# A change to a kernel

A Trainium2 kernel in Tile. Each change is traced through the code before it is run; then its result is given, and at the end why.

## The inputs

From the reference program:

~~~python
D_MODEL = 1024
BATCH = 1
SEQ = 512
DEPTH = 2
CHUNK = 64
N_MIXERS = 2
N_SB_LAYERS = (DEPTH + 1) // 2
N_RG_LAYERS = DEPTH // 2
SB_HEADS = 16
SB_HEAD_DIM = D_MODEL // SB_HEADS
Q_BLOCK = 128
RG_WIDTH = D_MODEL
RG_BLOCKS = 16
RG_BLOCK_DIM = RG_WIDTH // RG_BLOCKS
RG_CONV = 4
RG_C = 8.0
D_FF = 4 * D_MODEL
EPS = 1e-6
kernel_name = 'hybrid_stickbreak_rglru_encoder'
_drawn_inputs = setup_inputs
def setup_inputs(seed: int = 0) -> dict:
    key = jax.random.key(seed)
    ks = jax.random.split(key, 20)
    f32 = jnp.float32
    res_scale = (2.0 * DEPTH) ** -0.5
    x = jax.random.normal(ks[0], (BATCH, SEQ, D_MODEL), f32)
    norm_mix = 1.0 + 0.02 * jax.random.normal(ks[1], (DEPTH, D_MODEL), f32)
    norm_mlp = 1.0 + 0.02 * jax.random.normal(ks[2], (DEPTH, D_MODEL), f32)
    mlp_w1 = jax.random.normal(ks[3], (DEPTH, D_MODEL, D_FF), f32) * D_MODEL ** -0.5
    mlp_w2 = jax.random.normal(ks[4], (DEPTH, D_FF, D_MODEL), f32) * (D_FF ** -0.5 * res_scale)
    sb_w_qkv = jax.random.normal(ks[5], (N_SB_LAYERS, D_MODEL, 3 * D_MODEL), f32) * D_MODEL ** -0.5
    sb_w_o = jax.random.normal(ks[6], (N_SB_LAYERS, D_MODEL, D_MODEL), f32) * (D_MODEL ** -0.5 * res_scale)
    rg_w_in = jax.random.normal(ks[7], (N_RG_LAYERS, D_MODEL, 2 * RG_WIDTH), f32) * D_MODEL ** -0.5
    rg_conv_w = jax.random.normal(ks[8], (N_RG_LAYERS, RG_CONV, RG_WIDTH), f32) * RG_CONV ** -0.5
    rg_conv_b = 0.01 * jax.random.normal(ks[9], (N_RG_LAYERS, RG_WIDTH), f32)
    rg_w_a = jax.random.normal(ks[10], (N_RG_LAYERS, RG_BLOCKS, RG_BLOCK_DIM, RG_BLOCK_DIM), f32) * RG_BLOCK_DIM ** -0.5
    rg_b_a = 0.01 * jax.random.normal(ks[11], (N_RG_LAYERS, RG_WIDTH), f32)
    rg_w_x = jax.random.normal(ks[12], (N_RG_LAYERS, RG_BLOCKS, RG_BLOCK_DIM, RG_BLOCK_DIM), f32) * RG_BLOCK_DIM ** -0.5
    rg_b_x = 0.01 * jax.random.normal(ks[13], (N_RG_LAYERS, RG_WIDTH), f32)
    u = jax.random.uniform(ks[14], (N_RG_LAYERS, RG_WIDTH), f32, 0.9, 0.999)
    s = u ** (1.0 / RG_C)
    rg_lambda = jnp.log(s) - jnp.log1p(-s)
    rg_w_o = jax.random.normal(ks[15], (N_RG_LAYERS, RG_WIDTH, D_MODEL), f32) * (RG_WIDTH ** -0.5 * res_scale)
    norm_final = 1.0 + 0.02 * jax.random.normal(ks[16], (D_MODEL,), f32)
    return {'x': x, 'norm_mix': norm_mix, 'norm_mlp': norm_mlp, 'mlp_w1': mlp_w1, 'mlp_w2': mlp_w2,
            'sb_w_qkv': sb_w_qkv, 'sb_w_o': sb_w_o, 'rg_w_in': rg_w_in, 'rg_conv_w': rg_conv_w,
            'rg_conv_b': rg_conv_b, 'rg_w_a': rg_w_a, 'rg_b_a': rg_b_a, 'rg_w_x': rg_w_x,
            'rg_b_x': rg_b_x, 'rg_lambda': rg_lambda, 'rg_w_o': rg_w_o, 'norm_final': norm_final}
def setup_inputs(seed=0):
    import zlib
    import numpy as np
    out = dict(_drawn_inputs(seed))
    spreads = {}
    factors = {'norm_mix': 4.687,
     'norm_mlp': 3.514,
     'rg_conv_b': 13.136,
     'rg_b_a': 64.0,
     'rg_b_x': 51.19,
     'norm_final': 8.1}
    for name, (base, spread) in spreads.items():
        noise = np.random.default_rng([zlib.crc32(name.encode()), seed]).standard_normal(out[name].shape)
        drawn = base * np.exp(spread * noise) if base else spread * noise
        out[name] = __import__('jax').numpy.asarray(drawn.astype(out[name].dtype))
    for name, factor in factors.items():
        out[name] = (out[name] * factor).astype(out[name].dtype)
    return out
~~~

## The kernel

This version passes the check below. Parts that the changes do not touch are left out, as marked.

~~~python
from contextlib import ExitStack, nullcontext
from itertools import chain, count, islice
import numpy as np
import concourse.bass as bass
import concourse.tile as tile
from concourse import mybir
from concourse.masks import make_identity
from concourse._compat import with_exitstack
F32 = mybir.dt.float32
F32R = mybir.dt.float32r
AF = mybir.ActivationFunctionType
ALU = mybir.AluOpType
PSUM = bass.MemoryType.PSUM
P = 128
S = 512
D = 1024
C = D // P
DFF = 4096
H = 16
HD = 64
EPS = 1e-6
RG_C = 8.0
SCALE = HD ** -0.5
ASIDE, FRONT = 16, 64
START = [
# ... lines 26 to 29 left out
WARM = 10
CUT = 2
PACE = 23.7
SCORE0, SCORES = 12, 19
VAL0, VALS = 35, 21
HOLD = 3
LESS = 4
SUMS = 6
BROAD = 10
ORDER = """
# ... lines 40 to 48 left out
EARLY = 5
@with_exitstack
def hybrid_encoder(
    ctx: ExitStack,
    tc: tile.TileContext,
    xT: bass.AP,
    cols: bass.AP,
    w_qk: bass.AP,
    w_v: bass.AP,
# ... lines 58 to 66 left out
):
    nc = tc.nc
    V, A, G, PE = nc.vector, nc.scalar, nc.gpsimd, nc.tensor
    const = ctx.enter_context(tc.tile_pool(name="const", bufs=1))
    wpool = ctx.enter_context(tc.tile_pool(name="wpool", bufs=4))
    work = ctx.enter_context(tc.tile_pool(name="work", bufs=2))
    psum = ctx.enter_context(tc.tile_pool(name="psum", bufs=2, space=PSUM))
    TAGS = ("acc", "acc", "t", "t", "o", "o")
    turn = [0]
    def bank(tag=None):
        if tag is None:
            tag = TAGS[turn[0] % len(TAGS)]
            turn[0] += 1
        return psum.tile([P, S], F32, tag=tag, name=f"ps_{tag}")
    def f(ap):
        return ap.bitcast(F32)
    colt = const.tile([P, cols.shape[1]], F32, tag="colt", name="colt")
    def col(name):
        o, n = COLS[name]
        return colt[:, o : o + n]
    ones = const.tile([P, P], F32, tag="ones", name="ones")
    V.memset(ones, 1.0)
    ident = const.tile([P, P], F32, tag="ident", name="ident")
    make_identity(nc, ident)
    eps_t = const.tile([P, 1], F32, tag="eps", name="eps_t")
    V.memset(eps_t, EPS)
    x_t = const.tile([P, 2 * C * S + 3 * FRONT], F32R, tag="xg", name="xg")
    class Chunks:
        def __init__(self, i):
            self.start, self.down = FRONT + i * (C * S + 2 * FRONT), (0, 0)
        def __getitem__(self, at):
            p, c, cols = at
            a = self.start + c * S - self.down[bool(c or cols.start)]
            return x_t[p, a : a + S][:, cols]
    xgh, xgl = Chunks(0), Chunks(1)
    def x_down(*down):
        xgh.down = xgl.down = down
    bh = const.tile([P, C, S], F32R, tag="bh", name="bh")
    bl = const.tile([P, C, S], F32R, tag="bl", name="bl")
    def halves(gname, c, xc):
        g = col(gname)[:, c : c + 1]
        A.activation(xgh[:, c, :], xc, AF.Identity, scale=g)
        return V.scalar_tensor_tensor(
            xgl[:, c, :], xc, g, f(xgh[:, c, :]), ALU.mult, ALU.subtract
        )
    def inv_rms(ps):
        r = work.tile([P, S], F32, tag="r", name="r")
        A.activation(r, ps, AF.Sqrt, bias=eps_t, scale=1.0 / D)
        V.reciprocal(r, r)
        return r
    class Squares:
        def __init__(self):
            self.acc = work.tile([P, S], F32, tag="ssq", name="ssq", bufs=1)
            self.begun = False
        def chunk(self, c, xc, last=None, pool=None, e=V):
            if not self.begun:
                self.begun = True
                A.activation(self.acc, xc, AF.Square)
            else:
                sq = (pool or work).tile([P, S], F32, tag="sq", name="sq")
                A.activation(sq, xc, AF.Square)
                with tc.issue_after(last.ins) if last else nullcontext():
                    self.last = e.tensor_tensor(self.acc, self.acc, sq, ALU.add)
        def inv_rms(self):
            ps = bank("z")
            PE.matmul(ps, ones, self.acc, start=True, stop=True)
            return inv_rms(ps)
        def inv_squares(self, ps):
            for t in range(S // P):
                PE.matmul(
                    ps[:, t : t + 1], self.acc[:, t * P : (t + 1) * P], ones[:, 0:1],
                    start=True, stop=True,
                )
            n = S // P
            rr = work.tile([P, 2 * n], F32, tag="rr", name="rr", bufs=1)
            V.tensor_scalar(rr[:, :n], ps[:, :n], 1.0 / D, EPS, ALU.mult, ALU.add)
            V.reciprocal(rr[:, :n], rr[:, :n])
            V.tensor_scalar(rr[:, n:], rr[:, :n], -1.0, None, ALU.mult)
            return rr
    def slab_parts(src, cuts):
        raw = wpool.tile([P, C, P], F32, tag="raw", name="raw", bufs=3)
        wh = wpool.tile([P, C, P], F32R, tag="wh", name="wh")
        wl = wpool.tile([P, C, P], F32R, tag="wl", name="wl")
        def fetch(i, queue=nc.sync):
            k = slice(*cuts[i : i + 2])
            queue.dma_start(out=raw[:, k, :], in_=src[:, k, :])
        def part(i, high=A.copy, low=True):
            k = slice(*cuts[i : i + 2])
            if high:
                high(wh[:, k, :], raw[:, k, :])
            if high == V.tensor_copy or not low:
                return
            V.tensor_tensor(wl[:, k, :], raw[:, k, :], f(wh[:, k, :]), ALU.subtract)
        return wh, wl, fetch, part
# ... lines 161 to 163 left out
    def slab(src, cut=1, ks=range(C)):
        raws = rawpools[next(loads) % len(rawpools)]
        raw = raws.tile([P, C, P], F32, tag="raw", name="raw", bufs=3 if raws is wpool else 1)
# ... lines 167 to 169 left out
        wh = pool.tile([P, C, P], F32R, tag="wh", name="wh")
        wl = pool.tile([P, C, P], F32R, tag="wl", name="wl")
# ... lines 172 to 177 left out
    def three(ps, ah, al, wh, wl, start, stop):
        PE.matmul(ps, wh, ah, start=start, stop=False)
        PE.matmul(ps, wl, ah, start=False, stop=False)
        PE.matmul(ps, wh, al, start=False, stop=stop)
    def dense(src, ah, al, tag=None, halves=None, ks=range(C), ps=None):
        wh, wl = halves or slab(src, ks=ks)
        ps = bank(tag) if ps is None else ps
        for k in ks:
            three(ps, ah[:, k, :], al[:, k, :], wh[:, k, :], wl[:, k, :], k == ks[0], k == ks[-1])
        return ps
    def beside(ws, ah, al, pss, at, ks=range(C)):
        for i, k in enumerate(ks):
            if i in at:
                at[i]()
            for ps, (wh, wl) in zip(pss, ws):
                three(ps, ah[:, k, :], al[:, k, :], wh[:, k, :], wl[:, k, :], i == 0, i == C - 1)
    ctx.enter_context(tc.manual_schedule(engines={mybir.EngineType.PE}))
    lams = {
        n: const.tile([P, C], F32, tag=f"lam_{n}", name=n)
# ... lines 197 to 224 left out
    NB = S // P
    PAIRS = H // 2
    half = [slice(0, HD), slice(HD, P)]
    so, early = {}, {}
    home = ctx.enter_context(tc.tile_pool(name="home", bufs=1))
    HOMES = (*(("keep", 4),) * 4, *(("w3", 3),) * 3, ("osum", 1))
    def home_tile(tag, n, name):
        return home.tile([P, S], F32, tag=tag, name=name, bufs=n)
    with ExitStack() as actx:
        hp = actx.enter_context(tc.tile_pool(name="hp", bufs=2))
        sp = actx.enter_context(tc.tile_pool(name="sp", bufs=1))
        later = sp.tile([P, S], F32, tag="later", name="later")
# ... lines 237 to 242 left out
        for i in range(3):
            sc = sp.tile([P, S + 1], F32, tag=f"scan{i}", name=f"scan{i}")
# ... lines 245 to 247 left out
        for i in range(2):
            both = []
            for nm in ("h", "l"):
                t = sp.tile([P, 2 * P], F32R, tag=f"last{nm}{i}", name=f"last{nm}{i}")
# ... lines 252 to 256 left out
        def stacked(tag, parts):
            both = []
            for j in range(2):
                t = hp.tile([P, S], F32R, tag=f"{tag}{j}", name=f"{tag}{j}")
                for a, part in zip(half, parts):
                    nc.sync.dma_start(out=f(t[a, :]), in_=f(part[half[j], :]))
                both.append(t)
            return both
        def parted(x, tag):
            xh = hp.tile([P, S], F32R, tag=f"{tag}h", name=f"{tag}h", bufs=1)
            xl = hp.tile([P, S], F32R, tag=f"{tag}l", name=f"{tag}l", bufs=1)
            A.copy(xh, x)
            V.tensor_tensor(xl, x, f(xh), ALU.subtract)
            return xh, xl
        def q_halves(pair, ps):
            q[pair] = stacked("q", parted(ps, "x"))
        def first_halves(pq, pk):
            qh, ql = parted(pq, "x")
            h = hp.tile([P, S], F32R, tag="th", name="th", bufs=3)
            l = hp.tile([P, S], F32R, tag="tl", name="tl", bufs=3)
            A.copy(h, pk)
            V.tensor_tensor(l, pk, f(h), ALU.subtract)
            q[0], kh[0], kl[0] = (
                [hp.tile([P, S], F32R, tag=f"{tag}{j}", name=f"{tag}{j}") for j in range(2)]
                for tag in ("q", "kh", "kl")
            )
            for moves in (((q, 0, qh), (kh, 0, h), (kh, 1, h)), ((q, 1, ql), (kl, 0, l), (kl, 1, l))):
                for j in range(2):
                    for to, i, part in moves:
                        nc.sync.dma_start(out=f(to[0][j][half[i], :]), in_=f(part[half[j], :]))
        def k_halves(pair, ps):
            ks = hp.tile([P, S], F32, tag="ks", name="ks", bufs=1)
            V.tensor_tensor(ks, ps, norm["r"], ALU.mult)
            h, l = parted(ks, "x")
            kh[pair] = stacked("kh", (h, h))
            kl[pair] = stacked("kl", (l, l))
        def xg_step(ps, k, wh, wl):
            three(ps, xgh[:, k, :], xgl[:, k, :], wh[:, k, :], wl[:, k, :], k == 0, k == C - 1)
        def qk_steps(i, pair, then, halves=None, tag="acc"):
            if halves is None:
                with tc.issue_after(norm["copy"].ins):
                    halves = slab(w_qk[i, pair], CUT)
            wh, wl = halves
            ps = bank(tag)
            for k in range(C):
                xg_step(ps, k, wh, wl)
                if k == C - 1:
                    then(pair, ps)
                yield
        warm = bank("z")
        for _ in range(WARM):
            PE.matmul(warm[:, :P], ones, ones, start=True, stop=True)
        x_down(48, 48)
        xcs = [home_tile(tag, n, "x0") for tag, n in HOMES]
        parts = [slab_parts(w_qk[i, 0], (0, 2, 4, 6, 8)) for i in range(2)]
        parts += [slab_parts(w, (0, 4, 8)) for w in (w_qk[0, 1], w_qk[1, 1], w_v[0, 0], w_v[0, 1])]
        first = [bank("acc") for _ in range(2)]
        sums = work.tile([P, S], F32, tag="ssq", name="ssq", bufs=1)
        odd = hp.tile([P, S], F32, tag="ks", name="odd", bufs=1)
        sqs = [sums, odd, *(sc[:, :S] for sc in scans)]
        sqs += [work.tile([P, S], F32, tag=tag, name="sq") for tag in ("sq", "sq", "r")]
        others = {getattr(mybir.EngineType, e) for e in ("Activation", "DVE", "Pool", "SP")}
        with tc.manual_schedule(engines=others):
            for i in range(2):
                for j in range(2):
                    parts[j][2](i, A)
            nc.sync.dma_start(out=colt, in_=cols)
            A.activation(work.tile([P, 1], F32, tag="rt", name="early"), eps_t, AF.Sqrt)
            for c in range(C):
                nc.sync.dma_start(out=xcs[c], in_=xT[:, c, :])
                if c in (3, 5):
                    for j in range(2):
                        parts[j][2](c // 2 + 1)
            for j in range(2, 6):
                for i in range(2):
                    parts[j][2](i)
            parts[0][3](0, V.tensor_copy)
            for kind, c in START:
                if kind == "x":
                    halves("mix0", c, xcs[c])
                elif (kind, c) == ("q", 0):
                    parts[0][3](c, None)
                elif kind != "s":
                    parts["qknm".index(kind)][3](c)
                else:
                    A.activation(sqs[c], xcs[c], AF.Square)
                    for i in {1: (), 2: (1, 2)}.get(c, (c,) * bool(c)):
                        V.tensor_tensor(sums, sums, sqs[i], ALU.add)
            for k in range(C):
                for n, (low, y) in enumerate(((0, xgh), (0, xgl), (1, xgh))):
                    for i in range(2):
                        PE.matmul(
                            first[i], parts[i][low][:, k, :], y[:, k, :], start=k == n == 0,
                            stop=k == C - 1 and n == 2,
                        )
            first_halves(*first)
        def inverse():
            pc = bank("z")
            for t in range(NB):
                PE.matmul(
                    pc[:, t : t + 1], sums[:, t * P : (t + 1) * P], ones[:, 0:1],
                    start=True, stop=True,
                )
            rc, rp, rn = (work.tile([P, NB], F32, tag=n, name=n, bufs=1) for n in ("rc", "rp", "rn"))
            diag = work.tile([P, S], F32, tag="sq", name="diag")
# ... lines 362 to 371 left out
            pr = bank("z")
            PE.matmul(pr, ones, diag, start=True, stop=True)
            r = work.tile([P, S], F32, tag="r", name="r")
            with tc.high_priority():
# ... lines 376 to 378 left out
        def v_steps(m, tags=("acc",) * NB):
# ... lines 380 to 391 left out
            for t in range(NB):
                ts = slice(t * P, (t + 1) * P)
                ps = bank(tags[t])[:, : 2 * P]
                for k in range(C):
                    wh, wl = (u[:, k % 4, :] for u in ws[k // 4])
                    PE.matmul(ps, xgh[:, k, ts], wh, start=k == 0, stop=False)
                    PE.matmul(ps, xgh[:, k, ts], wl, start=False, stop=False)
                    PE.matmul(ps, xgl[:, k, ts], wh, start=False, stop=k == C - 1)
                    if k == C - 1:
                        vt = hp.tile([P, 4, P], F32R, tag=f"v{t}", name=f"v{t}")
# ... lines 402 to 410 left out
        def so_part(c):
            wh, wl = slab(w_so[c], ks=range(EARLY))
            ps = bank("acc")
            for k in range(EARLY):
                three(ps, bh[:, k, :], bl[:, k, :], wh[:, k, :], wl[:, k, :], k == 0, k == EARLY - 1)
                if k == EARLY - 1:
                    early[c] = hp.tile([P, S], F32, tag="early", name="early")
                    A.copy(early[c], ps)
                yield
        def so_steps(c, tag):
            wh, wl = slab(w_so[c], CUT)
            ps = bank(tag)
            so[c] = ps, wh, wl
            for k in range(C - 2):
                three(ps, bh[:, k, :], bl[:, k, :], wh[:, k, :], wl[:, k, :], k == 0, False)
                yield
        def so_more(c, k):
            ps, wh, wl = so[c]
            three(ps, bh[:, k, :], bl[:, k, :], wh[:, k, :], wl[:, k, :], False, k == C - 1)
            yield
        def so_late(c, tag, k0):
            ps = bank(tag)
            so[c] = ps, *late[c]
            for k in range(k0, C - 1):
                wh, wl = late[c]
                three(ps, bh[:, k, :], bl[:, k, :], wh[:, k, :], wl[:, k, :], k == k0, False)
                yield
        class Spread:
            def __init__(self, tiles, k0):
                self.tiles = [t.rearrange("p (k f) -> p k f", f=P) for t in tiles]
                self.k0 = k0
            def __getitem__(self, at):
                k = at[1] - self.k0
                return self.tiles[k // 4][:, k % 4, :]
        def late_slab(c, k0, tags):
            raw = wpool.tile([P, C, P], F32, tag="raw", name="raw", bufs=3)
            nc.sync.dma_start(out=raw[:, k0:, :], in_=w_so[c][:, k0:, :])
            n = (C - k0 + 3) // 4
            tiles = [hp.tile([P, S], F32R, tag=t, name=t) for t in tags]
            for i in range(n):
                a, b = k0 + 4 * i, min(k0 + 4 * i + 4, C)
                h, l = (t[:, : (b - a) * P].rearrange("p (k f) -> p k f", f=P) for t in tiles[i::n])
                A.copy(h, raw[:, a:b, :])
                V.tensor_tensor(l, raw[:, a:b, :], f(h), ALU.subtract)
            late[c] = Spread(tiles[:n], k0), Spread(tiles[n:], k0)
        late, marks = {}, {}
        turns = [0]
        def score_steps(pair):
            for j in range(2):
                for qb in range(NB):
# ... lines 461 to 463 left out
                    z = bank("z")
                    PE.matmul(z[:, :nn], lhsT, kh[pair][j][:, :nn], start=True, stop=False)
                    PE.matmul(z[:, :nn], lhsT, kl[pair][j][:, :nn], start=False, stop=True)
                    keep = home_tile("keep", 4, "keep")
                    pool = home if qb == NB - 1 else hp
                    wt = pool.tile([P, n], F32, tag=f"w{qb}", name=f"w{qb}", bufs=3)
# ... lines 470 to 491 left out
        def low():
            pair, o = lows.pop()
            V.tensor_tensor(bl[:, pair, :], o, f(bh[:, pair, :]), ALU.subtract)
        def value_steps(pair):
            po, ready, left = {}, {}, {}
            o = None
            def turn(j, kb):
# ... lines 499 to 505 left out
                if kb < NB - 1:
                    th = hp.tile([P, S], F32R, tag="th", name="th", bufs=3)
                    tl = hp.tile([P, S], F32R, tag="tl", name="tl", bufs=3)
# ... lines 509 to 517 left out
            def times(j, kb):
# ... lines 519 to 527 left out
                if kb == NB - 1:
                    tmp = hp.tile([HD, S], F32, tag="otmp", name="otmp", bufs=1)
# ... lines 530 to 532 left out
            for i, g in enumerate(order):
                turn(*g)
                yield
                if i == 1:
                    yield
                if i == 2 and lows:
                    with tc.issue_after(left[order[1]].ins):
                        low()
# ... lines 541 to 552 left out
        def qk(pair):
            if pair == 1:
                return [
                    (qk_steps(0, pair, q_halves, parts[2][:2], "t"), C),
                    (qk_steps(1, pair, k_halves, parts[3][:2], "o"), C),
                ]
            return [(qk_steps(1, pair, k_halves), C), (qk_steps(0, pair, q_halves), C)]
        for p in range(1, PAIRS):
            if p > 1 and p % 2 == 0:
                values = v_steps(p // 2)
            fill += qk(p)
# ... lines 564 to 571 left out
        LATE = sum(n for _, n in fill)
# ... lines 573 to 588 left out
        for i in range(n_fill):
# ... lines 590 to 603 left out
            if i == LATE // 2:
                soft.send(marks["keep"])
            while done < len(due) and due[done][0] < i + 1:
                next(chains[due[done][1]][0])
                done += 1
# ... lines 609 to 619 left out
    def add_x(c, ps):
        V.tensor_tensor(x[c], x[c], ps, ALU.add)
    def residual(srcs, gname, begun={}, ready={}):
        for c in range(C):
            add_x(c, begun[c][0] if c in begun else dense(srcs[c], bh, bl, halves=ready.get(c)))
            halves(gname, c, x[c])
    x_down(0, 0)
    residual(w_so, "mlp0", so, so_next)
    NQ = DFF // D
    HS = S // 2
    BLOCKS = 7
    class Ordered:
        def __init__(self, e):
            self.e, self.on, self.prev = e, False, None
        def __getattr__(self, name):
            def do(*args, **kwargs):
                with tc.issue_after(self.prev.ins) if self.prev else nullcontext():
                    ins = getattr(self.e, name)(*args, **kwargs)
                if self.on:
                    self.prev = ins
                return ins
            return do
        def turn(self, on):
            self.on, self.prev = on, None
    class Mlp:
        PRODUCTS = {
            "P1": (0, "b11", None, "X", 0, False),
            "P5": (5, "b11", "b12", "V", 3, False),
            "P6": (3, "b11", "b22", "X", 1, True),
            "P3": (4, "b22", None, "V", 1, False),
            "P7": (6, "b12", "b22", "X", 3, True),
            "P2": (1, "b21", None, "W", 0, False),
            "P4": (2, "b11", "b21", "X", 2, False),
        }
        SOURCES = {"b11": (0, 0), "b12": (0, 1), "b21": (1, 0), "b22": (1, 1)}
        BANKS = "oottaazz"
        def __init__(self, ctx, layer):
            self.layer, self.sq, self.first = layer, Squares(), None
            self.V, self.A = Ordered(V), Ordered(A)
            self.mp = ctx.enter_context(tc.tile_pool(name=f"mlp{layer}", bufs=2))
            self.c = [
                self.mp.tile([P, 2, S], F32, tag=f"c{i}", name=f"c{i}", bufs=1) for i in range(4)
            ]
            self.begun, self.a = set(), {}
            self.turns = count(4 * layer)
            self.blocks = ExitStack()
            self.bp = self.blocks.enter_context(tc.tile_pool(name=f"blocks{layer}", bufs=2))
            self.u, self.lows, self.s3, self.slots = {}, {}, {}, None
            t = self.bp.tile([P, C // 2 * S + ASIDE], F32R, tag="s41", name="s41", bufs=1)
            self.s41 = t[:, : C // 2 * S].rearrange("p (k s) -> p k s", s=S)
        def y(self, t, h):
            return self.c[t // 2 * 2 + h][:, t % 2, :]
        def bank(self):
            tag = self.BANKS[next(self.turns) % 8]
            return bank("acc" if tag == "a" else tag)
        def u_tile(self, p):
            if p:
                self.u[p] = self.u_tile(0)
            elif p not in self.u:
                self.u[p] = self.mp.tile([P, 2, 4, HS], F32, tag="u", name="u", bufs=1)
            return self.u[p]
        def square(self, t):
            self.squares = self.A.activation(t, t, AF.Square)
        def squared(self, c, also=None):
            if self.first is None:
                self.first = [self.bank() for _ in range(2)]
                ws = [slab(w_m1[self.layer, i]) for i in range(2)]
                beside(ws, xgh, xgl, self.first, {})
            if self.first:
                ps = self.first.pop(0)
            else:
                ps = dense(w_m1[self.layer, c], xgh, xgl, ps=self.bank())
            if also:
                also()
# ... lines 694 to 697 left out
        def places(self, p):
            if p not in self.a:
# ... lines 700 to 706 left out
                else:
                    self.a[p] = [
                        self.bp.tile([P, 2, BLOCKS, HS], F32R, tag=t, name=t, bufs=1)
# ... lines 710 to 712 left out
        def split(self, p, i, of, to):
            h, l = (t[:, i, to, :] for t in self.places(p))
            u = self.u[p][:, i, of, :]
            self.A.copy(h, u)
            self.ready = self.V.tensor_tensor(l, u, f(h), ALU.subtract)
        SUMS = (
            (2, 3, 2, ALU.subtract), (3, 0, 3, ALU.subtract), (0, 2, 0, ALU.subtract), (1, 0, 1, ALU.add),
        )
        def sums(self, p, i):
            u = self.u[p]
            for out, x, y, op in self.SUMS:
                self.V.tensor_tensor(u[:, i, out, :], u[:, i, x, :], u[:, i, y, :], op)
        def xa(self, block, k):
            lo, hi = slice(0, HS), slice(HS, S)
            if block in (0, 1, 2):
                c, ts = ((k, lo), (C // 2 + k, lo), (C // 2 + k, hi))[block]
                return xgh[:, c, ts], xgl[:, c, ts]
            if block == 3:
                return self.s2(k), self.lows[k][:, lo]
            if block == 6:
                return xgh[:, k, hi], self.lows[k][:, hi]
            ts = lo if block == 4 else hi
            return self.s41[:, k, ts], self.lows[C // 2 + k][:, ts]
        def s2(self, k):
            if k in self.s3:
                return (bh, bl)[k // 2][:, C - 1, k % 2 * HS : (k % 2 + 1) * HS]
            return xgl[:, k, HS:]
        def sums_of_x(self, k):
            lo, hi = slice(0, HS), slice(HS, S)
# ... lines 742 to 753 left out
        def low(self, c):
            n = len(self.lows)
            if n == 0:
                t = self.mp.tile([P, S], F32R, tag="low", name="low", bufs=1)
            else:
                tag, bufs = HOMES[0] if n % 2 else HOMES[C // 2]
                t = home.tile([P, S], F32R, tag=tag, name="low", bufs=bufs)
            self.lows[c] = t
            return t
        def halves_of_sums(self, k):
            lo, hi = slice(0, HS), slice(HS, S)
            u, v = x[k], x[C // 2 + k]
            if xgh.down[0]:
                s3 = xgh[:, k, hi]
            else:
                if k % 2 == 0:
                    self.pair = work.tile([P, S], F32R, tag="r", name="s3")
# ... lines 771 to 779 left out
        REPLACE = 19, 21, 24, 25
        LOWER = {15: (0, 0), 16: (1, 0), 17: (0, 1), 18: (0, 2), 22: (1, 1), 23: (1, 2)}
        def lower(self, i, part):
            def at(a, n):
                return x_t[:, a : a + n]
            def firsts(a):
                return at(a, 3 * S).rearrange("p (c s) -> p c s", s=S)[:, :, :HS]
            a = (xgh, xgl)[i].start
            if part:
                a += 2 * (part + 1) * S
                self.A.copy(at(a - ASIDE, 2 * S), at(a, 2 * S))
                return
            self.A.copy(at(a - FRONT, HS), at(a, HS))
            self.A.copy(firsts(a + S - ASIDE), firsts(a + S))
        def replace(self):
            k = min(self.s3)
            here = self.s2(k)
            self.A.copy(xgh[:, k, HS:], f(self.s3.pop(k)))
            self.A.copy(self.s2(k), f(here))
        def slots_of(self, p):
            if p == 0:
                u = self.u_tile(p)
                return [u[:, :, j, :] for j in range(4)]
            tags = ("sq", "sq", "r", "r")
            return [
                work.tile([P, S], F32, tag=t, name="u").rearrange("p (i n) -> p i n", i=2) for t in tags
            ]
        def split_slot(self, p, t, to):
            h, l = (a[:, :, to, :] for a in self.places(p))
            self.A.copy(h, t)
            self.V.tensor_tensor(l, t, f(h), ALU.subtract)
        def up(self, name, w, ps, new):
            block = self.PRODUCTS[name][0]
            w = [t.rearrange("p j (k n) -> p (j k) n", n=2 * P) for t in w]
            for i in range(2):
                for k in range(C // 2):
                    h, l = self.xa(block, k)
                    wh, wl = (t[:, k, i * P : (i + 1) * P] for t in w)
                    for n, (m, y) in enumerate(((wh, h), (wl, h), (wh, l))):
                        PE.matmul(
                            ps[:, i * HS : (i + 1) * HS], m, y,
                            start=new and i == k == n == 0,
                            stop=i == 1 and k == C // 2 - 1 and n == 2,
                            skip_group_check=not new,
                        )
        FROM_DOWN = {
# ... lines 826 to 828 left out
        FROM_UP = {
# ... lines 830 to 832 left out
        def units(self, sources, come_from):
            if self.slots is None:
                self.slots = {at: i for i, at in enumerate(come_from)}
            else:
                self.slots = {at: self.slots[old] for at, old in come_from.items()}
            return [{"src": src} for src in sources]
        def load(self, units, *ats):
            for g, tag in ats:
                t = self.bp.tile([P, 2, S], F32, tag=f"b{self.slots[g, tag]}", name=tag, bufs=1)
                nc.sync.dma_start(out=t.rearrange("p j n -> p (j n)"), in_=units[g]["src"](tag))
                units[g][tag] = t
        def from_up(self, q4):
            return self.units(
                [
                    lambda tag, p=p: w_up[self.layer, q4 - 1, p, *self.SOURCES[tag]].rearrange(
                        "p k n -> p (k n)"
                    )
                    for p in range(2)
                ],
                self.FROM_DOWN,
            )
        def from_down(self, q4):
            return self.units(
                [
                    lambda tag, g=g: w_dn[self.layer, q4, g, *self.SOURCES[tag]].rearrange(
                        "p j n -> p (j n)"
                    )
                    for g in range(2)
                ],
                self.FROM_UP,
            )
        def operand(self, raw):
            pool = wpools[next(slabs) % len(wpools)]
            wh = pool.tile([P, C, P], F32R, tag="wh", name="wh")
            wl = pool.tile([P, C, P], F32R, tag="wl", name="wl")
            wh, wl = (t.rearrange("p (j k) f -> p j (k f)", j=2) for t in (wh, wl))
            self.A.copy(wh, raw)
            self.V.tensor_tensor(wl, raw, f(wh), ALU.subtract)
            return wh, wl
        def source(self, unit, name):
            b = self.PRODUCTS[name][1]
            if b == "b21":
                t = wpool.tile([P, C, P], F32, tag="raw", name="raw", bufs=3)
                t = t.rearrange("p (j k) f -> p j (k f)", j=2)
                nc.sync.dma_start(out=t.rearrange("p j n -> p (j n)"), in_=unit["src"](b))
                unit[b] = t
            return unit[b]
        def added(self, unit, name, far=False):
            _, b, to, *_ = self.PRODUCTS[name]
            if far or name in self.FAR:
                G.dma_start(
                    out=unit[b].rearrange("p j n -> p (j n)"), in_=unit["src"](to), accum_op=ALU.add
                )
            elif to:
                self.V.tensor_tensor(unit[b], unit[b], unit[to], ALU.add)
        FAR = "P7", "P4"
        def times(self, name, g, i, w, ps, new, cols=slice(0, S)):
            block = self.PRODUCTS[name][0]
            ts = slice(i * P, (i + 1) * P)
            wh, wl = w
            for jj in range(2):
                h, l = (t[:, jj, block, ts] for t in self.a[g])
                first, last = new and g == jj == 0, g == jj == 1
                for n, (m, y) in enumerate(((h, wh), (h, wl), (l, wh))):
                    PE.matmul(
                        ps, m, y[:, jj, cols], start=first and n == 0,
                        stop=last and n == 2, skip_group_check=not new,
                    )
        def collect(self, name, i, ps, cols=slice(0, S)):
            out, less = self.PRODUCTS[name][4:]
            y = self.c[out][:, i, cols]
            t = NB * less + out // 2 * 2 + i
            scale = self.rr[:, t : t + 1]
            if (out, i) in self.begun:
                self.gained = self.V.scalar_tensor_tensor(y, ps, scale, y, ALU.mult, ALU.add)
            else:
                self.begun.add((out, i))
                A.activation(y, ps, AF.Identity, scale=scale)
        ORDERS = {
# ... lines 912 to 914 left out
        def order(self, kind):
            order = self.ORDERS[kind].split()
            return [(name, int(g)) for name, g in zip(order[::2], order[1::2])]
        def part(self, sums, name, g, w):
            to = self.PRODUCTS[name][3]
            if to not in sums:
                sums[to] = [self.bank() for _ in range(2)]
            for i in range(2):
                self.times(name, g, i, w, sums[to][i], name in ("P1", "P5", "P2"))
        UP = "P1", "P5", "P6", "P3", "P7", "P2", "P4"
        STEPS = 28
        def run(self, first, between, end):
            steps = []
            for q4 in range(NQ):
                kind = "last" if self.layer and q4 == NQ - 1 else "mid"
                if q4:
                    steps += [("up", q4, p, name) for p in range(2) for name in self.UP]
                steps += [("down", q4, g, name) for name, g in self.order(kind)]
            units, ws, sums, us = {("down", 0): first}, {}, {}, {}
            def place(i):
                return (i + self.STEPS // 2) % self.STEPS
            def unit(i):
                kind, q4, g, _ = steps[i]
                return units[kind, q4][g]
            done, made = set(), {}
            FARS = [("P6", 0)]
            def add(i, ahead=1):
                if i >= len(steps) or i in done or steps[i][3] not in ("P5", "P6"):
                    return
                *what, name = steps[i]
                far = what[0] == "down" and (name, what[2]) in FARS
                if ahead > (5 if far else 2 if name == "P5" else what[0] == "up"):
                    return
                if steps.index((*what, {"P5": "P1", "P6": "P5"}[name])) in made:
                    done.add(i)
                    self.added(unit(i), name, far=far)
            def make(i):
                if i >= len(steps):
                    return
                name = steps[i][3]
                ws[i] = made[i] = self.operand(self.source(unit(i), name))
                for before, x in (("P5", "P7"), ("P6", "P4")):
                    if name == before:
                        self.added(unit(i), x)
            def prepare(i):
                if i < len(steps) and steps[i][0] == "up" and steps[i][3] == "P7":
                    return
                if i - 1 in range(len(steps)) and i - 1 not in made and i > 2:
                    make(i - 1)
                if i < len(steps) and steps[i][0] == "down":
                    add(i, 0)
                    if waiting and place(i) in (20, 22, 23):
                        self.split_slot(*waiting.pop(0))
                make(i)
                for n in range(i + 1, i + 6):
                    add(n, n - i)
            def last_sums(u, which):
                for to, a, b, how in which:
                    self.V.tensor_tensor(u[to], u[a], u[b], how)
            def load(i):
# ... lines 975 to 981 left out
                elif at == 4:
                    units["down", q4] = self.from_down(q4)
                    self.load(units["down", q4], (0, "b11"), (0, "b12"), (1, "b11"))
                elif at == 11:
                    self.load(units["down", q4], (1, "b12"), (0, "b22"), (1, "b22"))
                elif at == 14 and q4 == NQ - 1:
                    end.ready()
                elif at == 22 and q4 < NQ - 1:
                    units["up", q4 + 1] = self.from_up(q4 + 1)
                    self.load(units["up", q4 + 1], (0, "b11"), (0, "b12"), (0, "b22"), (1, "b11"))
                elif at == 25 and q4 < NQ - 1:
                    self.load(units["up", q4 + 1], (1, "b12"), (1, "b22"))
            def leave(i):
# ... lines 995 to 998 left out
                bank = sums[kind, q4, p if kind == "up" else 0][self.PRODUCTS[name][3]]
                if kind == "down":
                    if q4 == 0 and self.s3 and place(i) in self.REPLACE:
                        self.replace()
                    apart = p and name == "P2" and self.layer and q4 == NQ - 1
                    if p and not apart:
                        self.collect(name, 0, bank[0])
                    if steps[min(ahead, len(steps) - 1)][0] == "down":
                        add(ahead, 0)
                    if p and not apart:
                        self.collect(name, 1, bank[1])
                    prepare(ahead)
                    if apart:
                        for n in range(2):
                            self.collect(name, n, bank[n])
                    if later and place(i) > 15:
                        later.pop()()
                    if q4 == 0:
                        x_down(FRONT, ASIDE)
                        if place(i) in self.LOWER:
                            self.lower(*self.LOWER[place(i)])
                    return
                u, three = us[p], bank.rearrange("p (i n) -> p i n", i=2)
                keep = {"P1": 0, "P6": 1, "P5": 2, "P7": 3}.get(name)
                if keep is not None:
                    self.A.copy(u[keep], three)
                at, x, y, op = {
# ... lines 1026 to 1033 left out
                    def fourth(u=u, three=three, p=p):
                        self.A.activation(u[3], three, AF.Relu)
                        self.square(u[3])
                        if p:
                            last_sums(u, self.SUMS[:2])
                        else:
                            self.sums(p, slice(0, 2))
# ... lines 1041 to 1047 left out
                if op:
                    def rest(u=u, at=at):
                        self.A.activation(u[at], u[at], AF.Relu)
                        self.square(u[at])
                        if p:
                            self.split_slot(p, u[at], at)
                    if p and name == "P3":
                        later.append(rest)
                    else:
                        rest()
                    if name == "P2" and not p:
                        self.split(p, slice(0, 2), slice(0, 3), slice(0, 3))
                elif name == "P4" and p:
                    last_sums(u, self.SUMS[2:3])
                    self.split_slot(p, u[2], 5)
                    later.append(lambda: last_sums(u, self.SUMS[3:]))
                    waiting[:] = [(p, u[j], 3 + j) for j in (0, 1, 3)]
                elif name in ("P5", "P6") and p:
                    n = ("P5", "P6").index(name)
                    self.split(0, n, slice(0, 4), slice(3, 7))
# ... lines 1068 to 1072 left out
            def beside():
                make(2)
                for e in (self.V, self.A):
                    e.turn(True)
            self.squared(C - 1, beside)
            self.split(1, 1, slice(0, 3), slice(0, 3))
# ... lines 1079 to 1125 left out
    with ExitStack() as mctx:
        mlp = Mlp(mctx, 0)
        dram = mctx.enter_context(tc.tile_pool(name="dram", bufs=1, space=bass.MemoryType.DRAM))
        away = dram.tile([P, C, S], F32, tag="away", name="away")
        squares = Squares()
        last = {}
        def feature(c, tag):
            pt = bank(tag)
            for t in range(NB):
                PE.transpose(
                    pt[:, t * P : (t + 1) * P], mlp.y(t, c // 4)[:, c % 4 * P : (c % 4 + 1) * P],
                    ident,
                )
            add_x(c, pt)
            last["low"] = halves("mix1", c, x[c])
        def end(ws, xs):
            x_down(0, 0)
            for i in range(2):
                for g in range(2):
                    mlp.times("P4", g, i, ws[g], xs[i], False)
                mlp.collect("P4", i, xs[i])
                if i == 0:
                    for c in range(4, C):
                        feature(c, "zzoo"[c - 4])
                        squares.chunk(c, x[c], e=G)
        def between(c):
            for n in {0: (0, 4), 1: (1, 5), 2: (2, 6), 3: (3,), 4: (7,)}.get(c, ()):
                nc.sync.dma_start(out=away[:, n, :], in_=x[n])
            if c == C - 1:
                soft.send(mlp.ready)
        def back():
            for c in range(C):
                x[c] = home_tile(*HOMES[c], "x")
                nc.sync.dma_start(out=x[c], in_=away[:, c, :])
# ... lines 1160 to 1174 left out
        with tc.tile_pool(name="squares", bufs=4) as pool:
# ... lines 1176 to 1178 left out
    wmore = wctx.enter_context(tc.tile_pool(name="wmore", bufs=2))
    with ExitStack() as rctx:
        rp1 = rctx.enter_context(tc.tile_pool(name="rp1", bufs=1))
        rp2 = rctx.enter_context(tc.tile_pool(name="rp2", bufs=2))
        GW = 3
        gates_h, gates_l = (
            rp1.tile([P, GW, 2, P], F32R, tag=t, name=t) for t in ("gh", "gl")
# ... lines 1186 to 1189 left out
        def gate_raw(c0):
            t = work.tile([P, S], F32, tag="sq", name="graw")
            t = t.rearrange("p (c i n) -> p c i n", c=4, i=2)
            G.dma_start(out=t, in_=w_gate[:, c0 : c0 + 4])
            for c in range(4):
                graw[c0 + c] = t[:, c]
        OV, OA = Ordered(V), Ordered(A)
        def gate_blocks(c):
            for j in range(2):
                a = slice(j * HD, (j + 1) * HD)
                yield gates_h[a, c % GW, :, a], gates_l[a, c % GW, :, a], graw[c][a]
        def gate_high(c):
            for wh, _, raw in gate_blocks(c):
                OA.copy(wh, raw)
        def gate_low(c):
            for wh, wl, raw in gate_blocks(c):
                OV.tensor_tensor(wl, raw, f(wh), ALU.subtract)
# ... lines 1207 to 1209 left out
        SLABS = "c2 z0 z1 c3 c4 c5 z2 c6 z3 c7 z4 z5 z6 z7".split()
        ws = {"c2": third}
        raws, fetched, made = {}, count(), count(3)
        def fetch(key):
            i = int(key[1:]) + (C if key[0] == "c" else 0)
            pool = wmore if next(fetched) % 4 == 3 else wpool
            raws[key] = pool.tile([P, C, P], F32, tag="raw", name="raw", bufs=3 if pool is wpool else 1)
            nc.sync.dma_start(out=raws[key], in_=w_ro[i] if key[0] == "o" else w_in[i])
        def weights_high(key):
            pool = wmore if next(made) % 6 > 3 else wpool
            wh = pool.tile([P, C, P], F32R, tag="wh", name="wh")
            wl = pool.tile([P, C, P], F32R, tag="wl", name="wl")
            ws[key] = wh, wl
            OA.copy(wh, raws[key])
        def weights_low(key):
            wh, wl = ws[key]
            OV.tensor_tensor(wl, raws.pop(key), f(wh), ALU.subtract)
        def weights_added(key):
            wh, wl = ws[key]
            OA.activation(wl, f(wh), AF.Copy, scale=-1.0)
            G.dma_start(out=wl, in_=raws.pop(key), accum_op=ALU.add)
        TURNS = ["t", "t", "o", *("acc", "acc", "t", "t") * 3]
        turns = count()
        def product(key):
            tag = TURNS[SLABS.index(key)]
            if key == "c2":
                ps[key] = bank(tag)
                beside([ws.pop(key)], xgh, xgl, [ps[key]], {6: norm})
            else:
                ps[key] = dense(None, xgh, xgl, halves=ws.pop(key), tag=tag)
        def norm():
            ps["norm"] = bank("z")
            PE.matmul(ps["norm"], ones, sq.acc, start=True, stop=True)
        def rms():
            nonlocal r
            r = work.tile([P, S], F32, tag="r", name="r")
            OA.activation(r, ps.pop("norm"), AF.Sqrt, bias=eps_t, scale=1.0 / D)
        def inverse():
            OV.reciprocal(r, r)
        def scaled(c):
            OV.tensor_tensor(ps[f"c{c}"], ps[f"c{c}"], r, ALU.mult)
        def taps_of(c):
            return [cw[:, i * C + c : i * C + c + 1] for i in range(4)]
        def first_tap(c):
            aa[c], xc[c], om[c] = (
                rp1.tile([P, S], F32, tag=t, name=t, bufs=n)
                for t, n in (("aa", 5), ("bt", 6), ("om", C))
            )
            OA.activation(
                xc[c], ps[f"c{c}"], AF.Identity, bias=col("conv_b")[:, c : c + 1],
                scale=taps_of(c)[3],
            )
        def taps(c):
            x0, p = xc[c], ps.pop(f"c{c}")
            for d in range(1, 4):
                OV.scalar_tensor_tensor(
                    x0[:, d:], p[:, : S - d], taps_of(c)[3 - d], x0[:, d:], ALU.mult, ALU.add
                )
        def high(c):
            i = C - 4 + c % 4
            gin[c] = bh[:, i, :], bl[:, i, :]
            OA.copy(gin[c][0], xc[c])
        def low(c):
            OV.tensor_tensor(gin[c][1], xc[c], f(gin[c][0]), ALU.subtract)
        def gates(c):
            xch, xcl = gin[c]
            gh, gl = gates_h[:, c % GW], gates_l[:, c % GW]
            pg[c] = []
            for i in range(2):
                pi = bank("zzoo"[next(turns) % 4])
                PE.matmul(pi, gh[:, i, :], xch, start=True, stop=False)
                PE.matmul(pi, gl[:, i, :], xch, start=False, stop=False)
                PE.matmul(pi, gh[:, i, :], xcl, start=False, stop=True)
                pg[c].append(pi)
        def sigmoids(c):
            for t, p, b in zip((aa, om), pg.pop(c), ("b_a", "b_x")):
                OA.activation(t[c], p, AF.Sigmoid, bias=col(b)[:, c : c + 1])
        def gated_input(c):
            OV.tensor_tensor(xc[c], om[c], xc[c], ALU.mult)
        def tanh(c):
            OA.activation(om[c], aa[c], AF.Tanh, scale=c4[:, c : c + 1])
        def exp(c):
            a0[c] = rp2.tile([P, S], F32, tag="a0", name="a0")
            OA.activation(a0[c], aa[c], AF.Exp, scale=c8[:, c : c + 1])
        def decay(c):
            d = rp2.tile([P, S], F32, tag="d", name="d")
            OV.scalar_tensor_tensor(d, a0[c], 1.0, om[c], ALU.add, ALU.mult)
            G.tensor_scalar(aa[c], d, -1.0, 1.0, ALU.mult, ALU.add)
            OV.scalar_tensor_tensor(xc[c], a0.pop(c), 1.0, xc[c], ALU.add, ALU.mult)
        def root(c):
            OA.activation(om[c], om[c], AF.Sqrt)
        def recur(c):
            OV.tensor_tensor(xc[c], xc[c], om[c], ALU.mult)
            OV.tensor_tensor_scan(om[c], aa[c], xc[c], 0.0, ALU.mult, ALU.add)
        def gate(c):
            z[c] = rp1.tile([P, S], F32, tag="z", name="z", bufs=6)
            OV.tensor_tensor(z[c], ps.pop(f"z{c}"), r, ALU.mult)
        def gelu(c):
            OA.activation(z[c], z[c], AF.Gelu_apprx_tanh)
        def times_gate(c):
            OV.tensor_tensor(z[c], om[c], z[c], ALU.mult)
        def out_high(c):
            OA.copy(bh[:, c, :], z[c])
        def out_low(c):
            OV.tensor_tensor(bl[:, c, :], z[c], f(bh[:, c, :]), ALU.subtract)
        STEPS = {
# ... lines 1316 to 1336 left out
    with ExitStack() as mctx:
        mlp = Mlp(mctx, 1)
        def between(c):
            t = c
            if t not in range(NB):
                return
            for h in range(2):
                pt = mlp.bank()
                for i in range(4):
                    PE.transpose(
                        pt[:, i * P : (i + 1) * P], x[4 * h + i][:, t * P : (t + 1) * P], ident
                    )
                A.copy(mlp.y(t, h), pt)
                mlp.begun.add((t // 2 * 2 + h, t % 2))
        gb = []
        def factors():
            for h in range(2):
                gb.append(home_tile(*HOMES[h], "gb"))
                nc.sync.dma_start(
                    out=gb[h], in_=g_final[:, h * S : (h + 1) * S].broadcast_to([P, S])
                )
# ... lines 1358 to 1361 left out
        EV, EA = Ordered(V), Ordered(A)
        def square(t, h, i, cols=slice(0, S), end=False):
            junk = work.tile([P, S], F32, tag="sq", name="junk")
            EA.activation(
                junk[:, cols], mlp.y(t, h)[:, cols], AF.Square, accum_out=ss[:, t, i : i + 1]
            )
            if not end:
                EA.activation(
                    bias[:, t : t + 1], ss[:, t, i : i + 1], AF.Identity,
                    bias=bias[:, t : t + 1] if i else eps_t, scale=1.0 / D,
                )
        def scaled(t, h, cols=slice(0, S), e=G):
            y = mlp.y(t, h)[:, cols]
            e.tensor_tensor(y, y, gb[h][:, cols], ALU.mult)
        def root(t, i):
            rt = work.tile([P, 1], F32, tag="rt", name="rt")
            EA.activation(rt, ss[:, t, i : i + 1], AF.Sqrt, bias=bias[:, t : t + 1], scale=1.0 / D)
            EV.reciprocal(rt, rt)
            return rt
        def leaves(t, h, queue):
            queue.dma_start(out=out[t * P : (t + 1) * P, h * S : (h + 1) * S], in_=mlp.y(t, h))
        def scaled_half(t, h, rt, queue):
            y = mlp.y(t, h)
            EA.activation(y, y, AF.Copy, scale=rt)
            leaves(t, h, queue)
        def whole_half(t, h, rt, cut=None, last=None):
            y = mlp.y(t, h)
            with tc.issue_after(last.ins) if last else nullcontext():
                EV.scalar_tensor_tensor(
                    y[:, cut:], y[:, cut:], rt, gb[h][:, cut:],
                    ALU.mult, ALU.mult,
                )
            if cut:
                EV.tensor_scalar(y[:, :cut], y[:, :cut], rt, None, ALU.mult)
            leaves(t, h, nc.sync)
# ... lines 1397 to 1434 left out
COLS = {}
# ... lines 1436 to 1442 left out
def _slabs(w):
    k, n = w.shape
    w = w.reshape(k // D, C, P, n // P, P).transpose(0, 3, 2, 1, 4)
    return np.ascontiguousarray(w.reshape(-1, P, C, P))
def _col(v):
    return v.reshape(-1, P).T
def kernel(**inputs):
# ... lines 1450 to 1453 left out
    cols = [
        g["norm_mix"][0], g["norm_mix"][1], g["norm_mlp"][0], g["norm_mlp"][1],
        g["rg_conv_w"][0], g["rg_conv_b"][0], g["rg_b_a"][0], g["rg_b_x"][0], g["rg_lambda"][0],
    ]
# ... lines 1458 to 1482 left out
    args = [
        nc.dram_tensor(f"in_{k}", a.shape, mybir.dt.from_np(a.dtype), kind="ExternalInput").ap()
        for k, a in arrays.items()
    ]
    args.append(nc.dram_tensor("out_0", (S, D), F32, kind="ExternalOutput").ap())
# ... lines 1488 to 1492 left out
~~~

## The check

Each version is built for the chip and then run in the instruction-level simulator with its race detector on. The run must end, and the outputs must be finite and agree with the reference within bounds. A version can fail by a data race, a semaphore race, a deadlock, NaN or inf, wrong values, a read of memory that it has not written, or a refusal by the build. The simulator fills memory that was never written with NaN and refuses most reads of bytes that still belong to an earlier tile. Tile gives a tile its slot at its first write; tiles of one tag take their slots in the order in which the code first writes them, while other ready work may be reordered; a deadlock over slots is found when the kernel is built.

## Change 1, to the kernel above

~~~diff
--- before.py
+++ after.py
@@ -94,13 +94,15 @@
     class Chunks:
         def __init__(self, i):
             self.start, self.down = FRONT + i * (C * S + 2 * FRONT), (0, 0)
+            self.whole = False
         def __getitem__(self, at):
             p, c, cols = at
-            a = self.start + c * S - self.down[bool(c or cols.start)]
+            a = self.start + c * S - self.down[bool(c or cols.start and not self.whole)]
             return x_t[p, a : a + S][:, cols]
     xgh, xgl = Chunks(0), Chunks(1)
-    def x_down(*down):
+    def x_down(*down, whole=False):
         xgh.down = xgl.down = down
+        xgh.whole = xgl.whole = whole
     bh = const.tile([P, C, S], F32R, tag="bh", name="bh")
     bl = const.tile([P, C, S], F32R, tag="bl", name="bl")
     def halves(gname, c, xc):
@@ -306,7 +308,7 @@
         warm = bank("z")
         for _ in range(WARM):
             PE.matmul(warm[:, :P], ones, ones, start=True, stop=True)
-        x_down(48, 48)
+        x_down(FRONT, 48, whole=True)
         xcs = [home_tile(tag, n, "x0") for tag, n in HOMES]
         parts = [slab_parts(w_qk[i, 0], (0, 2, 4, 6, 8)) for i in range(2)]
         parts += [slab_parts(w, (0, 4, 8)) for w in (w_qk[0, 1], w_qk[1, 1], w_v[0, 0], w_v[0, 1])]
~~~

### Trace

1. The hunks, in order.
 - `Chunks.__init__` gains `self.whole = False`. `__getitem__` picks the shift with `self.down[bool(c or cols.start and not self.whole)]`. This touches addresses inside the one const tile `x_t`, tag "xg".
 - `x_down(*down, whole=False)` stores the flag on both `xgh` and `xgl`.
 - The attention-phase call becomes `x_down(FRONT, 48, whole=True)` instead of `x_down(48, 48)`.
 - No pool tag, shape, PSUM bank or semaphore is touched.

2. Does the expression parse as intended? Python reads `c or (cols.start and (not self.whole))`. With `whole` True, c = 0 gives `None`, 0 or `False` for starts None, 0 and 128, so the index is 0 for every column slice. For c >= 1 the index is 1. With `whole` False the bracket is truthy exactly when `cols.start` is, which is the old expression. The default path is therefore unchanged.

3. Addresses, with C*S = 4096 and `x_t` 2*4096 + 192 = 8384 columns wide.
 - `xgh.start` = 64. Chunk 0: a = 64 - 64 = 0, columns 0..511. Chunk 1: a = 64 + 512 - 48 = 528, up to 1039. Chunk 4: a = 2064, up to 2575. Chunk 7: a = 3600, up to 4111.
 - `xgl.start` = 64 + 4096 + 128 = 4288. Chunk 0: a = 4224, up to 4735. Chunk 1: a = 4752, up to 5263. Chunk 7: a = 7824, up to 8335.
 - The lowest address is 0 and the highest 8335 of 8384, so no slice becomes negative or runs out. `xgh` chunk 7 stops at 4111, below 4224, so the two halves do not meet.

4. Is the hole that opens at 512..527 (and 4736..4751) ever read as NaN? A read goes through `x_t[p, a : a + S][:, cols]`, confined to one chunk's 512 columns. No printed attention access takes two chunks at once; `c * S` needs an integer. The hole is outside every such read.

5. Do writer and readers of chunk 0 agree? The write is in `halves("mix0", c, xcs[c])`, run from the START loop after the new `x_down` call: `xgh[:, 0, :]` writes 0..511, and the subtraction reads the same place and writes `xgl` at 4224..4735. The first projections read `y[:, k, :]` with k = 0, start None: columns 0..511. `xg_step` does likewise.
 - `v_steps` reads `xgh[:, k, ts]` with ts starts 0, 128, 256, 384. At t = 1, k = 0 the old rule would have chosen down[1] = 48, giving base 16 and a wrong window; `whole` makes it down[0] = 64, base 0, columns 128..255. At t = 3 it is 384..511. All were written, with the right values. For k = 1 the base is 528 in both writer and reader. This was the place where an unequal pair of shifts could have given wrong values, and the flag shuts it.

6. Does the flag leak into a later phase? `x_down(0, 0)` before `residual` passes no `whole`, so it becomes False on both objects. In `leave`, `x_down(FRONT, ASIDE)` again gives False: the first half of chunk 0 is down 64 and its second half down 16, as `lower` copies it with `a - FRONT` over HS columns. `end` calls `x_down(0, 0)` too. `halves_of_sums` tests `xgh.down[0]`, and the first value it can see after attention was set by `x_down(0, 0)`, not 64. Its own lines are partly left out, but its input state is the same as before.

7. Is the overwrite at `residual` still ordered behind the attention reads? Its first write, `xgh[:, 0, :]` at down 0, covers 64..575. Formerly the old chunks there were 0 (16..527) and 1 (528..1039); now they are 0 (0..511) and 1 (528..1039). The overlaps are with the same chunks, and even the `v_steps` t = 0 read at 0..127 still meets 64. The write of chunk 1 (576..1087) meets old chunks 1 and 2, as before. For `xgl` the write 4288..4799 meets old chunk 0 (4224..4735) and chunk 1 (4752..5263). Tile records these region dependencies on a single tile, so WAR waits are generated and no cyclic order is added.

8. Operand legality: offsets move by 16 elements, 64 bytes, so they keep the 4-byte alignment the Trainium skill's SBUF page asks for fp32. Partitions stay 0..127, and engines and dtypes are unchanged. Instruction count and neighbours on each queue are unchanged.

9. Left-out lines in START, `inverse`, `v_steps` and the fill loop could address `x_t` directly during attention; the printed direct uses are only in `lower`, in the MLP phase. Nothing printed lies in 0..15 or 4224..4239 during attention.

10. Weighing: no fault was met. The riskiest new access is the `v_steps` read of chunk 0 at a nonzero token start, closed by `cols.start and not self.whole`. The forecast is a pass with unchanged values.

Verdict before the run: it passes the check (chance of passing: 94 in 100).

### Result

The version passed the check. It also gave the right result on a Trainium2 chip.

## Why change 1 passed

A near version read memory that it had not written, or went out of bounds:

~~~text
RuntimeError: Attempt to read data for sbuf tensor xg_77 (id: 10) accessed memory that's partially uninitialized
~~~

From that version to this one:

~~~diff
--- before.py
+++ after.py
@@ -95,11 +95,13 @@
         def __init__(self, i):
             self.start, self.down = FRONT + i * (C * S + 2 * FRONT), (0, 0)
+            self.whole = False
         def __getitem__(self, at):
             p, c, cols = at
-            a = self.start + c * S - self.down[bool(c or cols.start)]
+            a = self.start + c * S - self.down[bool(c or cols.start and not self.whole)]
             return x_t[p, a : a + S][:, cols]
     xgh, xgl = Chunks(0), Chunks(1)
-    def x_down(*down):
+    def x_down(*down, whole=False):
         xgh.down = xgl.down = down
+        xgh.whole = xgl.whole = whole
     bh = const.tile([P, C, S], F32R, tag="bh", name="bh")
     bl = const.tile([P, C, S], F32R, tag="bl", name="bl")
@@ -307,5 +309,5 @@
         for _ in range(WARM):
             PE.matmul(warm[:, :P], ones, ones, start=True, stop=True)
-        x_down(FRONT, 48)
+        x_down(FRONT, 48, whole=True)
         xcs = [home_tile(tag, n, "x0") for tag, n in HOMES]
         parts = [slab_parts(w_qk[i, 0], (0, 2, 4, 6, 8)) for i in range(2)]
~~~

During attention, `x_down(FRONT, 48, whole=True)` shifts chunk 0 down by 64 and the others by 48. `halves` writes `xgh[:, 0, :]` with no column start, so at `x_t` columns 0..511; chunk 1 begins at 64 + 512 - 48 = 528. Columns 512..527 stay unwritten, and so do 4736..4751 in the `xgl` part.

The easiest place to break is `PE.matmul(ps, xgh[:, k, ts], wh, ...)` in `v_steps` with k = 0. Its `ts` starts at 128, 256 or 384 for t = 1, 2, 3. The near version chose the shift with `bool(c or cols.start)`, so these reads took 48 and base 16. At t = 1 they covered 144..271, written but 16 columns off. At t = 3 they covered 400..527, whose last 16 columns nobody had written. The message's "partially uninitialized" on `xg_77` fits that read, or the like one through `xgl`. The pair is likely, since the message names only the tensor.

`cols.start and not self.whole` makes every chunk 0 slice use 64: t = 3 reads 384..511. The rule is in the code: writer and readers of the same columns of a chunk must get one base. In the earlier kernel `x_down(48, 48)` protected the old expression, because both shifts were equal. The later `x_down` calls reset `whole` to False.

The trace in hindsight. Step 5 decided it: it worked out base 16 without the flag and base 0 with it, and named the `v_steps` reads. It foresaw a wrong window at t = 1; the near version's message shows uninitialized bytes, which the t = 3 window 400..527 reaches.

Step 9 is false: "Nothing printed lies in 0..15 or 4224..4239 during attention". By step 3, chunk 0 of `xgh` fills 0..511 and chunk 0 of `xgl` fills 4224..4735, so both ranges are written and read.

Recounted, the addresses of steps 3 and 7 hold. Step 9's doubt about left-out lines that might address `x_t` directly is settled for this run by the pass. Step 6 rested partly on the left-out lines of `halves_of_sums`.

To carry over. When a view picks its base offset from the column slice and the two offsets become unequal, compute the base for the whole-chunk write and for each sliced read, up to the last slice, where the window can reach an unwritten gap.
